# A change to a kernel

A Trainium2 kernel in Tile for eight cores. Each change is traced through the code before it is run; then its result is given, and at the end why.

## The inputs

From the reference program:

~~~python
D_MODEL = 1024
BATCH = 1
SEQ = 256
DEPTH = 2
ATTN_WIDTH = D_MODEL // 2
ATTN_HEAD_DIM = 64
ATTN_HEADS = ATTN_WIDTH // ATTN_HEAD_DIM
MOBA_BLOCK = 256
MOBA_TOPK = 3
Q_CHUNK = 128
SSD_INNER = D_MODEL // 2
SSD_HEAD_DIM = 64
SSD_HEADS = SSD_INNER // SSD_HEAD_DIM
SSD_GROUPS = 2
SSD_STATE = 128
SSD_CONV = 4
SSD_CHUNK = 256
SSD_CONV_CH = SSD_INNER + 2 * SSD_GROUPS * SSD_STATE
IN_COLS = 3 * ATTN_WIDTH + SSD_INNER + SSD_CONV_CH + SSD_HEADS
MIX_WIDTH = ATTN_WIDTH + SSD_INNER
CONF_KERNEL = 31
FFN_HIDDEN = -(-8 * D_MODEL // (3 * 256)) * 256
N_EVEN = (DEPTH + 1) // 2
N_ODD = DEPTH // 2
DN_ALPHA = (2 * DEPTH) ** 0.25
DN_BETA = (8 * DEPTH) ** -0.25
LN_EPS = 1e-5
RMS_EPS = 1e-5
kernel_name = 'moba_mamba2_conformer_deepnorm_hybrid'
_first_inputs = setup_float32
_narrow_inputs = setup_float32
~~~

The reference program's inputs, by name, type and shape, before any split over the cores:

~~~text
x: bfloat16 [1, 256, 1024]
mix_w_in: bfloat16 [1, 1024, 3080]
ssd_conv_w: bfloat16 [1, 4, 1024]
ssd_conv_b: bfloat16 [1, 1024]
ssd_dt_bias: bfloat16 [1, 8]
ssd_a_log: bfloat16 [1, 8]
ssd_d: bfloat16 [1, 8]
ssd_norm_w: bfloat16 [1, 512]
mix_w_out: bfloat16 [1, 1024, 1024]
conv_w_pw1: bfloat16 [1, 1024, 2048]
conv_b_pw1: bfloat16 [1, 2048]
conv_dw_w: bfloat16 [1, 31, 1024]
conv_dw_b: bfloat16 [1, 1024]
conv_ln_g: bfloat16 [1, 1024]
conv_ln_b: bfloat16 [1, 1024]
conv_w_pw2: bfloat16 [1, 1024, 1024]
conv_b_pw2: bfloat16 [1, 1024]
ffn_w_gate: bfloat16 [2, 1024, 2816]
ffn_w_up: bfloat16 [2, 1024, 2816]
ffn_w_down: bfloat16 [2, 2816, 1024]
ln_mix_g: bfloat16 [2, 1024]
ln_mix_b: bfloat16 [2, 1024]
ln_ffn_g: bfloat16 [2, 1024]
ln_ffn_b: bfloat16 [2, 1024]
~~~

## The kernel

This version passes the check below.

~~~python
import ml_dtypes
import numpy as np
import concourse.bass as bass
from concourse import mybir
AF = mybir.ActivationFunctionType
ALU = mybir.AluOpType
AX = mybir.AxisListType
BF = mybir.dt.bfloat16
F32 = mybir.dt.float32
ALL8 = ("core_a", "core_b", "hbm")
GROUPS = [list(range(8))]
ALPHA = 4 ** 0.25
EPS = 1e-5
NEG = -1e30
A_HI = 1.4140625
def input_shard_spec():
    return {
        "ssd_dt_bias": (None, ALL8),
        "ssd_a_log": (None, ALL8),
        "ssd_d": (None, ALL8),
        "conv_dw_w": (None, None, ALL8),
        "conv_dw_b": (None, ALL8),
        "ffn_w_gate": (None, None, ALL8),
        "ffn_w_up": (None, None, ALL8),
        "ffn_w_down": (None, ALL8, None),
    }
def _tables(nc):
    j = np.arange(256)
    slopes = np.stack([(2.0 ** (2 - h)) * j for h in range(8)]).astype(ml_dtypes.bfloat16)
    return nc.inline_tensor(slopes, name="k_slopes")
def kernel(tc, ins, outs):
    nc = tc.nc
    with tc.sbuf_pool(name="sb", bufs=1) as sb, tc.psum_pool(name="ps", bufs=1) as pp:
        with tc.manual_schedule():
            _body(tc, nc, ins, outs[0], sb, pp)
def _body(tc, nc, ins, out, sb, pp):
    pe, act, dve, pool, sp = nc.tensor, nc.scalar, nc.vector, nc.gpsimd, nc.sync
    t_slopes = _tables(nc)
    def S(name, shape, dtype=BF):
        return sb.tile(shape, dtype, name=name)
    def P(tag, shape, dtype=F32, name=None):
        return pp.tile(shape, dtype, name=name or tag, tag=tag)
    def acc(o, l, r, start=False, stop=False):
        pe.matmul(o, l, r, start=start, stop=stop, skip_group_check=True)
    w_in = ins["mix_w_in"]
    ones_m = S("ones_m", [128, 128])
    dve.memset(ones_m[:], 1.0 / 1024)
    warm_src = S("warm_src", [128, 256])
    dve.memset(warm_src[:], 0.0)
    zero_b = S("zero_b", [128, 128])
    dve.memset(zero_b[:], 0.0)
    zero_f = S("zero_f", [128, 128], F32)
    dve.memset(zero_f[:], 0.0)
    ones32 = S("ones32", [128, 128], F32)
    dve.memset(ones32[:], 1.0)
    ones_g = S("ones_g", [128, 128])
    dve.memset(ones_g[:], 1.0 / 256)
    eps_t = S("eps_t", [128, 2], F32)
    dve.memset(eps_t[:, 0:1], EPS)
    dve.memset(eps_t[:, 1:2], 1.0)
    q_aug = S("q_aug", [65, 256])
    k_aug = S("k_aug", [65, 256])
    dve.memset(q_aug[64:65, :], 0.125)
    cpad = S("cpad", [128, 259])
    dve.memset(cpad[:, 0:3], 0.0)
    hpad = S("hpad", [128, 286])
    dve.memset(hpad[:, 0:30], 0.0)
    pid_v = dve.partition_id()
    idblk = S("idblk", [128, 32])
    pwarm = P("p7", [128, 256], name="pwarm")
    def warm(n):
        for _ in range(n):
            pe.matmul(pwarm[:], ones_m[:], warm_src[:], start=True, stop=True)
    x_sb = S("x_sb", [128, 2, 1024])
    for t in range(2):
        sp.dma_start(out=x_sb[:, t, :], in_=ins["x"][0, t * 128 : (t + 1) * 128, :])
    pid = sp.partition_id()
    pid_a = act.partition_id()
    wq = S("wq", [128, 8, 5, 64])
    vd = S("vd", [128, 8, 65])
    SRC = {"q": 0, "k": 1, "v": 2, "z": 3, "xs": 4, "bc": 5}
    def load_seg(eng, p, dst, src):
        eng.dma_start(
            out=dst,
            in_=w_in[0, :, bass.ds(p * 64 + SRC[src] * 512, 64)].rearrange("(k p) c -> p k c", p=128),
        )
    act.dma_start(
        out=vd[:, :, 64:65],
        in_=w_in[0, :, bass.ds(pid_a + 3072, 1)].rearrange("(k p) c -> p k c", p=128),
    )
    load_seg(act, pid_a, wq[:, :, 0, :], "bc")
    load_seg(act, pid_a, wq[:, :, 1, :], "xs")
    act.preload_act_table_set("natural_log_exp_and_others")
    cvr = S("cvr", [5, 128])
    sp.dma_start(
        out=cvr[0:4, :].rearrange("k (a c) -> k a c", a=2),
        in_=ins["ssd_conv_w"][0].rearrange("k (a c) -> k a c", a=2)[:, :, bass.ds(pid * 64, 64)],
    )
    sp.dma_start(
        out=cvr[4:5, :].rearrange("k (a c) -> k a c", a=2),
        in_=ins["ssd_conv_b"].rearrange("k (a c) -> k a c", a=2)[:, :, bass.ds(pid * 64, 64)],
    )
    load_seg(sp, pid, wq[:, :, 2, :], "k")
    load_seg(sp, pid, wq[:, :, 3, :], "q")
    load_seg(sp, pid, wq[:, :, 4, :], "z")
    load_seg(sp, pid, vd[:, :, 0:64], "v")
    scal = S("scal", [128, 3])
    for i, nm in enumerate(("ssd_dt_bias", "ssd_a_log", "ssd_d")):
        pool.dma_start(out=scal[:, i : i + 1], in_=ins[nm][0, :].partition_broadcast(128))
    ident = S("ident", [128, 128])
    neg_a = S("neg_a", [128, 128])
    neg_s = S("neg_s", [128, 128])
    tri32 = S("tri32", [128, 128], F32)
    ident32 = S("ident32", [128, 128], F32)
    def select(dst, src, op, fill, step):
        pool.affine_select(dst[:], src[:], [[step, 128]], compare_op=op, fill=fill, base=0, channel_multiplier=-step)
    select(ident, zero_b, ALU.not_equal, 1.0, -1)
    pid_p = pool.partition_id()
    select(tri32, ones32, ALU.is_ge, 0.0, 1)
    select(ident32, zero_f, ALU.not_equal, 1.0, -1)
    select(neg_s, zero_b, ALU.is_ge, NEG, 1)
    pool.dma_start(out=k_aug[64:65, :], in_=t_slopes[bass.ds(pid_p, 1), :])
    select(neg_a, zero_b, ALU.is_ge, NEG, -1)
    for b in range(4):
        pool.tensor_copy(idblk[32 * b : 32 * b + 32, :], ident[32 * b : 32 * b + 32, 32 * b : 32 * b + 32])
    vecA = S("vecA", [40, 128])
    vecB = S("vecB", [59, 128])
    dww = S("dww", [31, 128])
    for c in (0, 64):
        sp.dma_start(out=vecA[32:40, c : c + 64], in_=ins["ssd_norm_w"][0, :].rearrange("(r p) -> r p", p=64))
    sp.dma_start(out=vecA[0:16, :], in_=ins["ln_mix_g"][:, :].rearrange("l (c p) -> (l c) p", p=128))
    sp.dma_start(out=vecA[16:32, :], in_=ins["ln_mix_b"][:, :].rearrange("l (c p) -> (l c) p", p=128))
    sp.dma_start(out=vecB[0:16, :], in_=ins["ln_ffn_g"][:, :].rearrange("l (c p) -> (l c) p", p=128))
    sp.dma_start(out=vecB[16:32, :], in_=ins["ln_ffn_b"][:, :].rearrange("l (c p) -> (l c) p", p=128))
    sp.dma_start(out=vecB[32:40, :], in_=ins["conv_ln_g"][0, :].rearrange("(c p) -> c p", p=128))
    sp.dma_start(out=vecB[40:48, :], in_=ins["conv_ln_b"][0, :].rearrange("(c p) -> c p", p=128))
    def late_vectors():
        yield sp.dma_start(out=vecB[48:56, :], in_=ins["conv_b_pw2"][0, :].rearrange("(c p) -> c p", p=128))
        yield sp.dma_start(out=vecB[56:57, :], in_=ins["conv_b_pw1"][:, bass.ds(pid * 128, 128)])
        yield sp.dma_start(out=vecB[57:58, :], in_=ins["conv_b_pw1"][:, bass.ds(pid * 128 + 1024, 128)])
        yield sp.dma_start(out=vecB[58:59, :], in_=ins["conv_dw_b"][:, :])
        yield sp.dma_start(out=dww[:], in_=ins["conv_dw_w"][0, :, :])
    wo = S("wo", [128, 8, 1024])
    wo_src = ins["mix_w_out"][0]
    wg = [S(f"wgu{l}", [128, 8, 2, 352]) for l in range(2)]
    wd = [S(f"wd{l}", [128, 3, 1024]) for l in range(2)]
    wp1 = S("wp1", [128, 8, 2, 128])
    wp2 = S("wp2", [128, 8, 1024])
    def load_wo(r0, r1):
        for half in range(2):
            yield sp.dma_start(
                out=wo[64 * half : 64 * half + 64, r0:r1, :],
                in_=wo_src[half * 512 + r0 * 64 : half * 512 + r1 * 64, :].rearrange("(r p) c -> p r c", p=64),
            )
    def load_gu(l, k0, k1):
        for i, nm in enumerate(("ffn_w_gate", "ffn_w_up")):
            yield sp.dma_start(
                out=wg[l][:, k0:k1, i, :],
                in_=ins[nm][l, k0 * 128 : k1 * 128, :].rearrange("(k p) c -> p k c", p=128),
            )
    def load_wd(l):
        yield sp.dma_start(out=wd[l][:, 0:2, :], in_=ins["ffn_w_down"][l, 0:256, :].rearrange("(m p) c -> p m c", p=128))
        yield sp.dma_start(out=wd[l][0:96, 2, :], in_=ins["ffn_w_down"][l, 256:352, :])
    def load_wp1():
        for i in range(2):
            yield sp.dma_start(
                out=wp1[:, :, i, :],
                in_=ins["conv_w_pw1"][0, :, bass.ds(pid * 128 + i * 1024, 128)].rearrange("(k p) c -> p k c", p=128),
            )
    def load_wp2(k0, k1):
        yield sp.dma_start(
            out=wp2[:, k0:k1, :],
            in_=ins["conv_w_pw2"][0, k0 * 128 : k1 * 128, :].rearrange("(k p) c -> p k c", p=128),
        )
    def after(trigger, *gens):
        for g in gens:
            for d in g:
                tc.add_manual_dep(
                    d.ins,
                    trigger.ins.name,
                    mybir.DependencyInfo(mybir.DependencyClass.Sync, mybir.DependencyReason.DATA),
                    reason="pace",
                )
    bcact = S("bcact", [128, 256])
    bcall = S("bcall", [64, 2048])
    src1 = S("src1", [128, 8, 32])
    m1 = S("m1", [128, 8, 32])
    CUTS = ((0, 2, 8), (0, 2, 4, 8), (0, 2, 8))
    xg = [
        [S(f"xg{i}{j}", [128, 8, (b - a) * 32]) for j, (a, b) in enumerate(zip(c[:-1], c[1:]))]
        for i, c in enumerate(CUTS)
    ]
    xo = [S(f"xo{i}", [128, 8, 32]) for i in range(3)]
    PIECES = ((0, 4), (4, 2), (6, 2))
    prs = [[S(f"prs{l}{h}", [128, 8, n, 32]) for h, (_, n) in enumerate(PIECES)] for l in range(2)]
    prd = [[S(f"prd{l}{h}", [128, 8, n * 32]) for h, (_, n) in enumerate(PIECES)] for l in range(2)]
    csrc = S("csrc", [128, 256])
    cdst = S("cdst", [128, 8, 32])
    fin = S("fin", [32, 1024])
    fing = [S(f"fing{h}", [32, 8, 512]) for h in range(2)]
    shared1 = [bcall, m1, *xg[0], *prd[0], *xg[1]]
    shared2 = [cdst, *xg[2], *prd[1], *fing]
    g_reg = pe.partition_id() // 4
    warm(8)
    xT = S("xT", [128, 8, 256])
    for t in range(2):
        for h in range(2):
            pt = P(f"p{2 * t + h}", [128, 4, 128], BF, name=f"xTp{t}{h}")
            for k in range(4):
                kk = h * 4 + k
                pe.transpose(pt[:, k, :], x_sb[:, t, kk * 128 : (kk + 1) * 128], ident[:])
            (act.copy if h else dve.tensor_copy)(xT[:, h * 4 : h * 4 + 4, t * 128 : (t + 1) * 128], pt[:])
    warm(3)
    cvT = S("cvT", [128, 5], F32)
    scal32 = S("scal32", [128, 3], F32)
    dve.tensor_copy(scal32[:], scal[:])
    cdiag = S("cdiag", [128, 4, 128])
    dI = S("dI", [128, 64])
    a_hi = S("a_hi", [128, 128])
    a_lo = S("a_lo", [128, 128])
    xTown = S("xTown", [128, 8, 32])
    pdt = P("p5", [128, 2], name="pdt")
    for t in range(2):
        for k in range(8):
            pe.matmul(pdt[:, t : t + 1], xT[:, k, t * 128 : (t + 1) * 128], vd[:, k, 64:65], start=k == 0, stop=k == 7)
    ptc = P("p4", [128, 5], BF, name="ptc")
    pe.transpose(ptc[0:64, :], cvr[:, 64:128], ident[0:5, 0:5])
    pe.transpose(ptc[64:128, :], cvr[:, 0:64], ident[0:5, 0:5])
    dtw = S("dtw", [128, 12], F32)
    negA = S("negA", [128, 1], F32)
    act.activation(negA[:], scal32[:, 1:2], AF.Exp)
    act.activation(dtw[:, 0:2], pdt[:], AF.Abs, bias=scal32[:, 0:1])
    act.activation(dtw[:, 2:4], dtw[:, 0:2], AF.Exp, scale=-1.0)
    act.activation(dtw[:, 4:6], dtw[:, 2:4], AF.Ln, bias=eps_t[:, 1:2])
    act.preload_act_table_set("silu_and_others")
    dve.tensor_copy(cvT[:], ptc[:])
    for k in range(2):
        dve.tensor_scalar(cdiag[:, k, :], ident[:], cvT[:, k : k + 1], None, ALU.mult)
    dve.tensor_scalar(dtw[:, 6:8], pdt[:], scal32[:, 0:1], 0.0, ALU.add, ALU.max)
    for k in range(2, 4):
        dve.tensor_scalar(cdiag[:, k, :], ident[:], cvT[:, k : k + 1], None, ALU.mult)
    dve.tensor_tensor(dtw[:, 8:10], dtw[:, 6:8], dtw[:, 4:6], ALU.add)
    dt = dtw[:, 8:10]
    nadt = S("nadt", [128, 2], F32)
    dve.tensor_scalar(nadt[:], dt, negA[:, 0:1], None, ALU.mult)
    pac = P("p4", [128, 2], name="pac")
    pbx = P("p6", [128, 256], name="pbx")
    for k in range(8):
        pe.matmul(pbx[:], wq[:, k, 0:2, :].rearrange("p a b -> p (a b)"), xT[:, k, :], start=k == 0, stop=k == 7)
    dve.tensor_copy(cpad[:, 3:259], pbx[:])
    warm(3)
    pcv = P("p0", [128, 256], name="pcv")
    for k in range(4):
        pe.matmul(pcv[:], cdiag[:, k, :], cpad[:, k : k + 256], start=k == 0, stop=k == 3)
    bc_silu = act.activation(bcact[:], pcv[:], AF.Silu, bias=cvT[:, 4:5])
    act.preload_act_table_set("exp_and_others")
    pkq = P("p1", [128, 256], name="pkq")
    for k in range(8):
        pe.matmul(pkq[:], wq[:, k, 2:4, :].rearrange("p a b -> p (a b)"), xT[:, k, :], start=k == 0, stop=k == 7)
    pe.matmul(pac[:, 0:1], tri32[:], nadt[:, 0:1], start=True, stop=True)
    pe.matmul(pac[:, 1:2], ones32[:], nadt[:, 0:1], start=True, stop=False)
    pe.matmul(pac[:, 1:2], tri32[:], nadt[:, 1:2], start=False, stop=True)
    pxs = P("p3", [128, 2, 64], BF, name="pxs")
    for t in range(2):
        pe.transpose(pxs[:, t, :], bcact[64:128, t * 128 : (t + 1) * 128], ident[64:128, 64:128])
    dve.tensor_scalar(dI[64:128, :], ident[64:128, 64:128], scal32[64:128, 2:3], None, ALU.mult)
    dve.tensor_copy(k_aug[0:64, :], pkq[0:64, :])
    dve.tensor_scalar(q_aug[0:64, :], pkq[64:128, :], 0.125, None, ALU.mult)
    acs = S("acs", [128, 2], F32)
    dve.tensor_copy(acs[:], pac[:])
    nacb = S("nacb", [128, 2, 128], F32)
    dve.tensor_scalar(nacb[:], acs[:].unsqueeze(2).to_broadcast([128, 2, 128]), -1.0, None, ALU.mult)
    pS = P("p2", [128, 384], name="pS")
    pe.matmul(pS[:, 0:128], ident[:], neg_a[:], start=True, stop=False)
    pe.matmul(pS[:, 0:128], q_aug[:, 0:128], k_aug[:, 0:128], start=False, stop=True)
    pe.matmul(pS[:, 256:384], ident[:], neg_a[:], start=True, stop=False)
    pe.matmul(pS[:, 256:384], q_aug[:, 128:256], k_aug[:, 128:256], start=False, stop=True)
    pe.matmul(pS[:, 128:256], q_aug[:, 128:256], k_aug[:, 0:128], start=True, stop=True)
    pD = P("p4", [128, 384], name="pD")
    pe.matmul(pD[:, 0:128], nacb[:, 0, :], ident32[:], start=True, stop=False)
    pe.matmul(pD[:, 0:128], ident[:], neg_s[:], start=False, stop=True)
    pe.matmul(pD[:, 128:256], nacb[:, 1, :], ident32[:], start=True, stop=True)
    pe.matmul(pD[:, 256:384], nacb[:, 1, :], ident32[:], start=True, stop=False)
    pe.matmul(pD[:, 256:384], ident[:], neg_s[:], start=False, stop=True)
    pz = P("p6", [128, 256], name="pz")
    for k in range(8):
        pe.matmul(pz[64:128, :], wq[:, k, 4, :], xT[:, k, :], start=k == 0, stop=k == 7)
    nmx = S("nmx", [128, 2], F32)
    dve.reduce_max(nmx[:, 0:1], pS[:, 0:128], axis=AX.X, negate=True)
    dve.reduce_max(nmx[:, 1:2], pS[:, 128:384], axis=AX.X, negate=True)
    xst = S("xst", [128, 2, 64])
    for t in range(2):
        dve.tensor_scalar(xst[:, t, :], pxs[:, t, :], dt[:, t : t + 1], None, ALU.mult)
    v_sb = S("v_sb", [128, 2, 64])
    pr = S("pr", [128, 384])
    sm = S("sm", [128, 2], F32)
    dec = S("dec", [128, 384])
    act.activation(pr[:, 0:128], pS[:, 0:128], AF.Exp, bias=nmx[:, 0:1], accum_out=sm[:, 0:1])
    act.activation(pr[:, 128:384], pS[:, 128:384], AF.Exp, bias=nmx[:, 1:2], accum_out=sm[:, 1:2])
    act.activation(dec[:, 0:256], pD[:, 0:256], AF.Exp, bias=acs[:, 0:1])
    act.activation(dec[:, 256:384], pD[:, 256:384], AF.Exp, bias=acs[:, 1:2])
    zt = S("zt", [128, 256])
    zh = S("zh", [128, 256])
    zs = S("zs", [128, 256])
    act.activation(zt[64:128, :], pz[64:128, :], AF.Tanh, scale=0.5)
    act.activation(zh[64:128, :], pz[64:128, :], AF.Copy, scale=0.5)
    pv = P("p5", [128, 2, 64], name="pv")
    rs = S("rs", [128, 2], F32)
    prn = S("prn", [128, 384])
    pT = P("p2", [128, 384], BF, name="pT")
    pts = S("pts", [128, 384])
    src1f = src1[:].rearrange("p s t -> p (s t)")
    def collective(shared, n):
        return tc.collective(replica_groups=GROUPS, shared_outs=[t[:] for t in shared], sems=n)
    cur = {}
    def send(dst, src, acq, **kw):
        cc = cur["cc"]
        s = cc.sems[cur["i"]]
        cur["i"] += 1
        inc = cc.remote_dma_broadcast_einops(dst, src, remote_sem=s, **kw)
        cc.wait_inc(s, inc, acquire=[acq])
        return cc.last_trigger
    def allgather(dst, src, acq):
        return send(dst, src, acq, repeat="R p f -> S p R f")
    def alltoall(dst, src, acq):
        return send(dst, src, acq, rearrange="R p S f -> S p R f")
    with collective(shared1, 10) as cc:
        cur.update(cc=cc, i=0)
        allgather(bcall[:].rearrange("p (r f) -> p r f", r=8), bcact[0:64, :], bcall[:])
        after(bc_silu, load_wo(0, 2), load_wo(2, 4), load_wo(4, 6))
        pcb = P("p0", [128, 384], name="pcb")
        for i in range(2):
            pe.matmul(
                pcb[:, 0:256],
                bcall[:, bass.ds(g_reg * 512 + i * 256, 128)],
                bcall[:, bass.ds(g_reg * 512 + 1024 + i * 256, 256)],
                start=i == 0,
                stop=i == 1,
            )
        for i in range(2):
            pe.matmul(
                pcb[:, 256:384],
                bcall[:, bass.ds(g_reg * 512 + i * 256 + 128, 128)],
                bcall[:, bass.ds(g_reg * 512 + 1024 + i * 256 + 128, 128)],
                start=i == 0,
                stop=i == 1,
            )
        for t in range(2):
            for k in range(8):
                pe.matmul(pv[:, t, :], xT[:, k, t * 128 : (t + 1) * 128], vd[:, k, 0:64], start=k == 0, stop=k == 7)
        act.copy(v_sb[:], pv[:])
        act.preload_act_table_set("natural_log_exp_and_others")
        dve.reciprocal(rs[:, 0:1], sm[:, 0:1])
        dve.reciprocal(rs[:, 1:2], sm[:, 1:2])
        dve.tensor_scalar(prn[:, 0:128], pr[:, 0:128], rs[:, 0:1], None, ALU.mult)
        pn = dve.tensor_scalar(prn[:, 128:384], pr[:, 128:384], rs[:, 1:2], None, ALU.mult)
        for i in range(3):
            pe.transpose(pT[:, i * 128 : (i + 1) * 128], prn[:, i * 128 : (i + 1) * 128], ident[:])
        G = S("G", [128, 384])
        dve.tensor_tensor(G[:, 0:256], dec[:, 0:256], pcb[:, 0:256], ALU.mult)
        dve.tensor_tensor(G[:, 256:384], dec[:, 256:384], pcb[:, 256:384], ALU.mult)
        py = P("p1", [128, 256], name="py")
        acc(py[64:128, :], dI[64:128, :], bcact[64:128, :], start=True)
        acc(py[64:128, 0:128], xst[:, 0, :], G[:, 0:128], stop=True)
        acc(py[64:128, 128:256], xst[:, 0, :], G[:, 128:256])
        acc(py[64:128, 128:256], xst[:, 1, :], G[:, 256:384], stop=True)
        dve.tensor_copy(pts[:], pT[:])
        dve.scalar_tensor_tensor(zs[64:128, :], zt[64:128, :], 1.0, zh[64:128, :], ALU.add, ALU.mult)
        dve.tensor_tensor(src1f[64:128, :], py[64:128, :], zs[64:128, :], ALU.mult)
        pO = P("p3", [64, 256], name="pO")
        pe.matmul(pO[:, 0:128], v_sb[:, 0, :], pts[:, 0:128], start=True, stop=True)
        pe.matmul(pO[:, 128:256], v_sb[:, 0, :], pts[:, 128:256], start=True, stop=False)
        pe.matmul(pO[:, 128:256], v_sb[:, 1, :], pts[:, 256:384], start=False, stop=True)
        dve.tensor_copy(src1f[0:64, :], pO[:])
        alltoall(m1[:], src1[:], m1[:])
        after(pn, load_wo(6, 8), load_gu(0, 0, 4))
        vTa = S("vTa", [128, 40])
        pta = P("p4", [128, 40], BF, name="pta")
        pe.transpose(pta[:], vecA[:], ident[0:40, 0:40])
        warm(6)
        dve.tensor_copy(vTa[:], pta[:])
        def expand(eng, nm, ap):
            t = S(nm, [128, 8, 32])
            (eng.tensor_copy if eng is dve else eng.copy)(t[:], ap.unsqueeze(2).to_broadcast([128, 8, 32]))
            return t
        nwx = expand(dve, "nwx", vTa[:, 32:40])
        dve.tensor_scalar(a_hi[:], ident[:], A_HI, None, ALU.mult)
        dve.tensor_scalar(a_lo[:], ident[:], ALPHA - A_HI, None, ALU.mult)
        dve.tensor_copy(xTown[:], xT[:, :, bass.ds(pid_v * 32, 32)])
        def residual(parts, xres):
            for ap, c0, n in parts:
                acc(ap, a_hi[:], xres[:, c0 : c0 + n, :], start=True)
                acc(ap, a_lo[:], xres[:, c0 : c0 + n, :])
        def two_banks(t0, t1, nm):
            return [(P(t, [128, 4, 32], name=f"{nm}{i}")[:], 4 * i, 4) for i, t in enumerate((t0, t1))]
        sq = S("sq", [128, 8, 32])
        act.activation(sq[64:128], m1[64:128], AF.Square)
        mw = S("mw", [128, 8, 32])
        dve.tensor_tensor(mw[64:128], m1[64:128], nwx[64:128], ALU.mult)
        pms = P("p5", [128, 2, 32], name="pms")
        po = two_banks("p6", "p0", "po1")
        residual(po, xTown)
        for r in range(8):
            pe.matmul(
                pms[:, r // 4, :], ones_g[64:128, :], sq[64:128, r, :],
                start=r % 4 == 0, stop=r % 4 == 3,
            )
        warm(4)
        lnt = S("lnt", [128, 2, 32], F32)
        rst = S("rst", [128, 2, 32])
        act.activation(lnt[64:128], pms[64:128], AF.Ln, bias=eps_t[64:128, 0:1])
        act.activation(rst[64:128], lnt[64:128], AF.Exp, scale=-0.5)
        ga = expand(dve, "ga", vTa[:, 0:8])
        rmsd = dve.tensor_tensor(
            m1[64:128].rearrange("p (g r) t -> p g r t", g=2),
            mw[64:128].rearrange("p (g r) t -> p g r t", g=2),
            rst[64:128].unsqueeze(2).to_broadcast([64, 2, 4, 32]),
            ALU.mult,
        )
        ba = expand(dve, "ba", vTa[:, 16:24])
        def linear_tok(parts, w, rhs):
            def mm(r, c):
                ap, c0, _ = parts[c // 4]
                acc(ap[:, c - c0, :], w[:, r, c * 128 : (c + 1) * 128], rhs[:, r, :], stop=r == 7)
            for r in range(4):
                for c in range(8):
                    mm(r, c)
            for h in range(2):
                for r in range(4, 8):
                    for c in range(4 * h, 4 * h + 4):
                        mm(r, c)
        def bc_t(ap, n):
            return ap.unsqueeze(1).to_broadcast([128, n, 32])
        def layer_norm(nm, parts, gx, bx, dst, tags, warms, after_exp=None, cuts=(0, 4, 8), on_piece=None):
            s2 = S(f"s2{nm}", [128, 8, 32])
            pm = P(tags[0], [128, 32], name=f"pm{nm}")
            pq = P(tags[1], [128, 32], name=f"pq{nm}")
            if nm == "c":
                ub = parts
                act.activation(s2[:], ub[:], AF.Square)
                spans = [(0, 8)]
            else:
                ub = S(f"ub{nm}", [128, 8, 32])
                spans = [(c0, n) for _, c0, n in parts]
            for i, (c0, n) in enumerate(spans):
                if nm != "c":
                    dve.tensor_copy(ub[:, c0 : c0 + n, :], parts[i][0])
                    act.activation(s2[:, c0 : c0 + n, :], parts[i][0], AF.Square)
            for i, (c0, n) in enumerate(spans):
                for k in range(c0, c0 + n):
                    acc(pm[:], ones_m[:], ub[:, k, :], start=k == 0, stop=k == 7)
                for k in range(c0, c0 + n):
                    acc(pq[:], ones_m[:], s2[:, k, :], start=k == 0, stop=k == 7)
            warm(warms)
            mb = S(f"mb{nm}", [128, 32])
            ms = S(f"ms{nm}", [128, 32], F32)
            vr = S(f"vr{nm}", [128, 32], F32)
            rstd = S(f"rstd{nm}", [128, 32])
            v = S(f"v{nm}", [128, 8, 32])
            act.activation(ms[:], pm[:], AF.Square)
            act.copy(mb[:], pm[:])
            dve.tensor_tensor(vr[:], pq[:], ms[:], ALU.subtract)
            dve.tensor_tensor(v[:, 0:4], ub[:, 0:4], bc_t(mb[:], 4), ALU.subtract)
            dve.tensor_scalar(vr[:], vr[:], 0.0, EPS, ALU.max, ALU.add)
            dve.tensor_tensor(v[:, 4:8], ub[:, 4:8], bc_t(mb[:], 4), ALU.subtract)
            act.activation(vr[:], vr[:], AF.Ln)
            act.activation(rstd[:], vr[:], AF.Exp, scale=-0.5)
            if after_exp:
                act.preload_act_table_set(after_exp)
            dve.tensor_tensor(v[:], v[:], gx[:], ALU.mult)
            last = []
            pieces = list(zip(cuts[:-1], cuts[1:]))
            def scale(a, b):
                dve.tensor_tensor(v[:, a:b], v[:, a:b], bc_t(rstd[:], b - a), ALU.mult)
            scale(*pieces[0])
            for i, (a, b) in enumerate(pieces):
                if i + 1 < len(pieces):
                    scale(*pieces[i + 1])
                last.append(dve.tensor_tensor(dst[:, a:b], v[:, a:b], bx[:, a:b], ALU.add))
                if on_piece:
                    on_piece(i, a, b)
            return last
        def gather(i):
            def piece(j, a, b):
                t = xg[i][j]
                allgather(t[:], xo[i][:, a:b, :].rearrange("p c t -> p (c t)"), t[:])
            return piece
        def gathered(i):
            def chunk(k):
                j = max(j for j, a in enumerate(CUTS[i][:-1]) if a <= k)
                n = CUTS[i][j + 1] - CUTS[i][j]
                return xg[i][j][:].rearrange("p r (c t) -> p r c t", c=n)[:, :, k - CUTS[i][j], :]
            return chunk
        after(rmsd, load_gu(0, 4, 8))
        linear_tok(po, wo, m1)
        done = layer_norm(
            "a", po, ga, ba, xo[0], ("p1", "p2"), 12, after_exp="silu_and_others", cuts=CUTS[0], on_piece=gather(0)
        )
        after(done[0], late_vectors(), load_wd(0), load_wp1())
        warm(8)
        vTb = S("vTb", [128, 59])
        vT = S("vT", [128, 3], F32)
        dwT = S("dwT", [128, 31])
        dblk = S("dblk", [128, 31, 32])
        ex = {}
        def prep_vectors():
            ptv = P("p0", [128, 59], BF, name="ptv")
            pe.transpose(ptv[:], vecB[:], ident[0:59, 0:59])
            ptd = P("p6", [128, 31], BF, name="ptd")
            pe.transpose(ptd[:], dww[:], ident[0:31, 0:31])
            dve.tensor_copy(vTb[:], ptv[:])
            dve.tensor_copy(vT[:], ptv[:, 56:59])
            dve.tensor_copy(dwT[:], ptd[:])
        def prep_expand(group):
            for eng, nm, ap in group:
                ex[nm] = expand(eng, nm, ap)
        def ffn(l, xk, xown, nm, extra):
            pgu = [P(f"p{3 + m}", [128, 2, 256], name=f"pgu{nm}{m}") for m in range(3)]
            h = S(f"h{nm}", [128, 3, 256])
            sg = S(f"sg{nm}", [128, 3, 256])
            MM = (128, 128, 96)
            def gu(m, i, k):
                acc(
                    pgu[m][0 : MM[m], i, :], wg[l][:, k, i, m * 128 : m * 128 + MM[m]], xk(k),
                    start=k == 0 and i == 0, stop=k == 7,
                )
            for m in range(3):
                for i in range(2):
                    for k in range(2):
                        gu(m, i, k)
            if extra:
                prep_vectors()
                prep_expand(((dve, "gb", vTb[:, 0:8]), (dve, "bb", vTb[:, 16:24]), (act, "gc", vTb[:, 32:40])))
            for m in range(3):
                for i in range(2):
                    for k in range(2, 8):
                        gu(m, i, k)
                mm = MM[m]
                act.activation(sg[0:mm, m, :], pgu[m][0:mm, 0, :], AF.Silu)
                dve.tensor_tensor(h[0:mm, m, :], sg[0:mm, m, :], pgu[m][0:mm, 1, :], ALU.mult)
                if extra and m == 0:
                    prep_expand(((act, "bc", vTb[:, 40:48]), (dve, "pb", vTb[:, 48:56])))
                if extra and m == 1:
                    prep_expand(((act, "gd", vTa[:, 8:16]), (dve, "bd", vTa[:, 24:32])))
            act.preload_act_table_set("natural_log_exp_and_others")
            pd = {}
            for tag, cs in (("p6", (0, 1)), ("p0", (2, 3)), ("p3", (4,)), ("p4", (5,)), ("p5", (6,)), ("p6", (7,))):
                t = P(tag, [128, len(cs), 8, 32], name=f"pd{nm}{cs[0]}")
                for j, c in enumerate(cs):
                    pd[c] = (t, j)
            def down(c, m):
                t, j = pd[c]
                acc(
                    t[:, j, :, :], wd[l][0 : MM[m], m, c * 128 : (c + 1) * 128], h[0 : MM[m], m, :],
                    start=m == 0 and j == 0, stop=m == 2,
                )
            def evac(c, eng):
                t, _ = pd[c]
                p = 0 if c < 4 else 1 if c < 6 else 2
                c0 = c - PIECES[p][0]
                n = 2 if c < 4 else 1
                f = act.copy if eng is act else dve.tensor_copy
                return f(prs[l][p][:, :, c0 : c0 + n, :].rearrange("p s c t -> p c s t"), t[:])
            def ship(p):
                alltoall(prd[l][p][:], prs[l][p][:].rearrange("p s c t -> p s (c t)"), prd[l][p][:])
            for c in range(4):
                for m in range(2):
                    down(c, m)
            pout = [(P("p1", [128, 4, 32], name=f"pout{nm}0")[:], 0, 4), (P("p2", [128, 2, 32], name=f"pout{nm}1")[:], 4, 2)]
            for c in range(4):
                down(c, 2)
            evac(0, dve)
            evac(2, act)
            ship(0)
            for c in (4, 5):
                for m in range(3):
                    down(c, m)
            evac(4, dve)
            evac(5, act)
            ship(1)
            for c in (6, 7):
                for m in range(3):
                    down(c, m)
            last = evac(6, dve)
            evac(7, act)
            ship(2)
            pout.append((P("p0", [128, 2, 32], name=f"pout{nm}2")[:], 6, 2))
            residual(pout, xown)
            warm(3)
            for p, (ap, c0, n) in enumerate(pout):
                for r in range(8):
                    acc(ap.rearrange("p c t -> p (c t)"), ident[:], prd[l][p][:, r, :], stop=r == 7)
            return pout, last
        po, trig = ffn(0, gathered(0), xo[0], "f", True)
        after(trig, load_wp2(0, 2), load_wp2(2, 4))
        done = layer_norm(
            "b", po, ex["gb"], ex["bb"], xo[1], ("p3", "p4"), 12, after_exp="sigmoid_and_others", cuts=CUTS[1], on_piece=gather(1)
        )
        after(done[-1], load_wp2(4, 6), load_wp2(6, 8), load_gu(1, 0, 4))
        dve.tensor_tensor(
            dblk[:],
            idblk[:].unsqueeze(1).to_broadcast([128, 31, 32]),
            dwT[:].unsqueeze(2).to_broadcast([128, 31, 32]),
            ALU.mult,
        )
        prep_expand(((dve, "ge", vTb[:, 8:16]), (dve, "be", vTb[:, 24:32])))
        warm(8)
        xk = gathered(1)
        pvg = [P(f"p{5 + i}", [128, 256], name=f"pvg{i}") for i in range(2)]
        for k0, k1 in ((0, 2), (2, 4), (4, 8)):
            for i in (1, 0):
                for k in range(k0, k1):
                    acc(pvg[i][:], wp1[:, k, i, :], xk(k), start=k == 0, stop=k == 7)
    with collective(shared2, 8) as cc:
        cur.update(cc=cc, i=0)
        sgm = S("sgm", [128, 256])
        act.activation(sgm[:], pvg[1][:], AF.Sigmoid, bias=vT[:, 1:2])
        act.preload_act_table_set("natural_log_exp_and_others")
        dve.scalar_tensor_tensor(hpad[:, 30:286], pvg[0][:], vT[:, 0:1], sgm[:], ALU.add, ALU.mult)
        warm(4)
        pb = [P(f"p{b}", [128, 256], name=f"pb{b}") for b in range(4)]
        for t in range(8):
            for b in range(4):
                for d in range(4):
                    tap = 4 * t + d
                    if tap < 31:
                        pe.matmul(
                            pb[b][32 * d : 32 * d + 32, :], dblk[32 * b : 32 * b + 32, tap, :],
                            hpad[32 * b : 32 * b + 32, tap : tap + 256],
                            start=t == 0, stop=tap + 4 >= 31, skip_group_check=True, tile_position=(32 * b, 32 * d),
                        )
        pbs = S("pbs", [128, 4, 256])
        for b in range(4):
            (act.copy if b % 2 else dve.tensor_copy)(pbs[:, b, :], pb[b][:])
        pdw = P("p4", [128, 256], name="pdw")
        warm(2)
        for b in range(4):
            pe.matmul(
                pdw[32 * b : 32 * b + 32, :], idblk[:], pbs[:, b, :],
                start=True, stop=True, skip_group_check=True, tile_position=(0, 32 * b),
            )
        cs = act.activation(csrc[:], pdw[:], AF.Identity, bias=vT[:, 2:3])
        alltoall(cdst[:], csrc[:].rearrange("p (s t) -> p s t", s=8), cdst[:])
        after(cs, load_gu(1, 4, 8), load_wd(1))
        po = two_banks("p5", "p6", "po2")
        residual(po, xo[1])
        for ap, c0, n in po:
            acc(ap, ident[:], ex["pb"][:, c0 : c0 + n, :])
        warm(8)
        hn = S("hn", [128, 8, 32])
        hs = S("hs", [128, 8, 32])
        def silu_half(i, a, b):
            act.activation(hs[:, a:b], hn[:, a:b], AF.Silu)
        layer_norm("c", cdst, ex["gc"], ex["bc"], hn, ("p0", "p1"), 10, after_exp="silu_and_others", on_piece=silu_half)
        act.preload_act_table_set("natural_log_exp_and_others")
        linear_tok(po, wp2, hs)
        layer_norm(
            "d", po, ex["gd"], ex["bd"], xo[2], ("p2", "p3"), 12, after_exp="silu_and_others", cuts=CUTS[2], on_piece=gather(2)
        )
        warm(8)
        po, trig = ffn(1, gathered(2), xo[2], "g", False)
        x4 = S("x4", [128, 8, 32])
        pf = [P(t, [32, 4, 128], BF, name=f"pf{i}") for i, t in enumerate(("p5", "p6"))]
        layer_norm("e", po, ex["ge"], ex["be"], x4, ("p3", "p4"), 12)
        for i in range(2):
            for c in range(4):
                pe.transpose(pf[i][:, c, :], x4[:, 4 * i + c, :], ident[:])
            (act.copy if i else dve.tensor_copy)(
                fin[:, i * 512 : i * 512 + 512], pf[i][:].rearrange("p c f -> p (c f)")
            )
            allgather(fing[i][:], fin[:, i * 512 : i * 512 + 512], fing[i][:])
    for i in range(2):
        sp.dma_start(
            out=out[0, :, i * 512 : (i + 1) * 512].rearrange("(r t) c -> t r c", r=8), in_=fing[i][:]
        )
~~~

## The check

Each version is built for the chip and then run in the instruction-level simulator with its race detector on. The run must end, and the outputs must be finite and agree with the reference within bounds. A version can fail by a data race, a semaphore race, a deadlock, NaN or inf, wrong values, a read of memory that it has not written, or a refusal by the build. The simulator fills memory that was never written with NaN and refuses most reads of bytes that still belong to an earlier tile. Tile gives a tile its slot at its first write; tiles of one tag take their slots in the order in which the code first writes them, while other ready work may be reordered; a deadlock over slots is found when the kernel is built. The race detector takes semaphore waits and drains, with what follows from them, as order. Queue order serves between TensorE's matmuls and transposes, except in the row-tile case below; on another engine it does not order a compute instruction's write after an earlier compute instruction's read, whatever the distance. It also counts as data races, when nothing orders them, two engines on one PSUM bank and 32-partition quadrant, reads included; two matmuls from different row tiles of one tiling mode into one bank and quadrant; and two Pool instructions in which different Q7 cores both read or both write the same 16 partitions, the cores being counted from each operand's start partition. A wait on an engine's compute instruction covers its earlier compute instructions. Most reads of SBUF or PSUM bytes last written under another tensor's name are refused, padding included.

## Change 1, to the kernel above

~~~diff
--- before.py
+++ after.py
@@ -263,7 +263,7 @@
     pxs = P("p3", [128, 2, 64], BF, name="pxs")
     for t in range(2):
         pe.transpose(pxs[:, t, :], bcact[64:128, t * 128 : (t + 1) * 128], ident[64:128, 64:128])
-    dve.tensor_scalar(dI[64:128, :], ident[64:128, 64:128], scal32[64:128, 2:3], None, ALU.mult)
+    dve.tensor_scalar(dI[64:128, :], ident[64:128, 64:128], scal32[64:128, 2:3], 0.5, ALU.mult, ALU.mult)
     dve.tensor_copy(k_aug[0:64, :], pkq[0:64, :])
     dve.tensor_scalar(q_aug[0:64, :], pkq[64:128, :], 0.125, None, ALU.mult)
     acs = S("acs", [128, 2], F32)
@@ -276,6 +276,7 @@
     pe.matmul(pS[:, 256:384], ident[:], neg_a[:], start=True, stop=False)
     pe.matmul(pS[:, 256:384], q_aug[:, 128:256], k_aug[:, 128:256], start=False, stop=True)
     pe.matmul(pS[:, 128:256], q_aug[:, 128:256], k_aug[:, 0:128], start=True, stop=True)
+    pv = P("p5", [128, 2, 64], name="pv")
     pD = P("p4", [128, 384], name="pD")
     pe.matmul(pD[:, 0:128], nacb[:, 0, :], ident32[:], start=True, stop=False)
     pe.matmul(pD[:, 0:128], ident[:], neg_s[:], start=False, stop=True)
@@ -283,14 +284,12 @@
     pe.matmul(pD[:, 256:384], nacb[:, 1, :], ident32[:], start=True, stop=False)
     pe.matmul(pD[:, 256:384], ident[:], neg_s[:], start=False, stop=True)
     pz = P("p6", [128, 256], name="pz")
-    for k in range(8):
-        pe.matmul(pz[64:128, :], wq[:, k, 4, :], xT[:, k, :], start=k == 0, stop=k == 7)
     nmx = S("nmx", [128, 2], F32)
     dve.reduce_max(nmx[:, 0:1], pS[:, 0:128], axis=AX.X, negate=True)
     dve.reduce_max(nmx[:, 1:2], pS[:, 128:384], axis=AX.X, negate=True)
     xst = S("xst", [128, 2, 64])
     for t in range(2):
-        dve.tensor_scalar(xst[:, t, :], pxs[:, t, :], dt[:, t : t + 1], None, ALU.mult)
+        dve.tensor_scalar(xst[:, t, :], pxs[:, t, :], dt[:, t : t + 1], 0.5, ALU.mult, ALU.mult)
     v_sb = S("v_sb", [128, 2, 64])
     pr = S("pr", [128, 384])
     sm = S("sm", [128, 2], F32)
@@ -300,11 +299,7 @@
     act.activation(dec[:, 0:256], pD[:, 0:256], AF.Exp, bias=acs[:, 0:1])
     act.activation(dec[:, 256:384], pD[:, 256:384], AF.Exp, bias=acs[:, 1:2])
     zt = S("zt", [128, 256])
-    zh = S("zh", [128, 256])
     zs = S("zs", [128, 256])
-    act.activation(zt[64:128, :], pz[64:128, :], AF.Tanh, scale=0.5)
-    act.activation(zh[64:128, :], pz[64:128, :], AF.Copy, scale=0.5)
-    pv = P("p5", [128, 2, 64], name="pv")
     rs = S("rs", [128, 2], F32)
     prn = S("prn", [128, 384])
     pT = P("p2", [128, 384], BF, name="pT")
@@ -345,17 +340,19 @@
                 start=i == 0,
                 stop=i == 1,
             )
+        for k in range(8):
+            pe.matmul(pz[64:128, :], wq[:, k, 4, :], xT[:, k, :], start=k == 0, stop=k == 7)
+        act.activation(zt[64:128, :], pz[64:128, :], AF.Tanh, scale=0.5)
+        dve.reciprocal(rs[:, 0:1], sm[:, 0:1])
+        dve.reciprocal(rs[:, 1:2], sm[:, 1:2])
+        dve.tensor_scalar(prn[:, 0:128], pr[:, 0:128], rs[:, 0:1], None, ALU.mult)
+        dve.tensor_scalar(prn[:, 128:384], pr[:, 128:384], rs[:, 1:2], None, ALU.mult)
+        for i in range(3):
+            pe.transpose(pT[:, i * 128 : (i + 1) * 128], prn[:, i * 128 : (i + 1) * 128], ident[:])
         for t in range(2):
             for k in range(8):
                 pe.matmul(pv[:, t, :], xT[:, k, t * 128 : (t + 1) * 128], vd[:, k, 0:64], start=k == 0, stop=k == 7)
         act.copy(v_sb[:], pv[:])
-        act.preload_act_table_set("natural_log_exp_and_others")
-        dve.reciprocal(rs[:, 0:1], sm[:, 0:1])
-        dve.reciprocal(rs[:, 1:2], sm[:, 1:2])
-        dve.tensor_scalar(prn[:, 0:128], pr[:, 0:128], rs[:, 0:1], None, ALU.mult)
-        pn = dve.tensor_scalar(prn[:, 128:384], pr[:, 128:384], rs[:, 1:2], None, ALU.mult)
-        for i in range(3):
-            pe.transpose(pT[:, i * 128 : (i + 1) * 128], prn[:, i * 128 : (i + 1) * 128], ident[:])
         G = S("G", [128, 384])
         dve.tensor_tensor(G[:, 0:256], dec[:, 0:256], pcb[:, 0:256], ALU.mult)
         dve.tensor_tensor(G[:, 256:384], dec[:, 256:384], pcb[:, 256:384], ALU.mult)
@@ -365,19 +362,20 @@
         acc(py[64:128, 128:256], xst[:, 0, :], G[:, 128:256])
         acc(py[64:128, 128:256], xst[:, 1, :], G[:, 256:384], stop=True)
         dve.tensor_copy(pts[:], pT[:])
-        dve.scalar_tensor_tensor(zs[64:128, :], zt[64:128, :], 1.0, zh[64:128, :], ALU.add, ALU.mult)
+        zs_i = dve.scalar_tensor_tensor(zs[64:128, :], zt[64:128, :], 1.0, pz[64:128, :], ALU.add, ALU.mult)
         dve.tensor_tensor(src1f[64:128, :], py[64:128, :], zs[64:128, :], ALU.mult)
         pO = P("p3", [64, 256], name="pO")
         pe.matmul(pO[:, 0:128], v_sb[:, 0, :], pts[:, 0:128], start=True, stop=True)
         pe.matmul(pO[:, 128:256], v_sb[:, 0, :], pts[:, 128:256], start=True, stop=False)
         pe.matmul(pO[:, 128:256], v_sb[:, 1, :], pts[:, 256:384], start=False, stop=True)
-        dve.tensor_copy(src1f[0:64, :], pO[:])
+        act.copy(src1f[0:64, :], pO[:])
+        act.preload_act_table_set("natural_log_exp_and_others")
         alltoall(m1[:], src1[:], m1[:])
-        after(pn, load_wo(6, 8), load_gu(0, 0, 4))
+        after(zs_i, load_wo(6, 8), load_gu(0, 0, 4), load_gu(0, 4, 8))
         vTa = S("vTa", [128, 40])
         pta = P("p4", [128, 40], BF, name="pta")
         pe.transpose(pta[:], vecA[:], ident[0:40, 0:40])
-        warm(6)
+        warm(10)
         dve.tensor_copy(vTa[:], pta[:])
         def expand(eng, nm, ap):
             t = S(nm, [128, 8, 32])
@@ -396,28 +394,53 @@
         sq = S("sq", [128, 8, 32])
         act.activation(sq[64:128], m1[64:128], AF.Square)
         mw = S("mw", [128, 8, 32])
-        dve.tensor_tensor(mw[64:128], m1[64:128], nwx[64:128], ALU.mult)
+        for r in (0, 4):
+            dve.tensor_tensor(mw[64:128, r : r + 4], m1[64:128, r : r + 4], nwx[64:128, r : r + 4], ALU.mult)
+        ga = expand(dve, "ga", vTa[:, 0:8])
+        ba = expand(dve, "ba", vTa[:, 16:24])
         pms = P("p5", [128, 2, 32], name="pms")
         po = two_banks("p6", "p0", "po1")
         residual(po, xTown)
-        for r in range(8):
-            pe.matmul(
-                pms[:, r // 4, :], ones_g[64:128, :], sq[64:128, r, :],
-                start=r % 4 == 0, stop=r % 4 == 3,
-            )
-        warm(4)
+        py0 = P("p1", [128, 8, 32], name="py0")
+        py1 = [P(t, [128, 4, 32], name=f"py1{t}") for t in ("p2", "p3")]
+        order = [(r, c) for r in range(4) for c in range(8)]
+        order += [(r, c) for h in range(2) for r in range(4, 8) for c in range(4 * h, 4 * h + 4)]
+        def attn_part(r, c):
+            ap, c0, _ = po[c // 4]
+            acc(ap[:, c - c0, :], wo[0:64, r, c * 128 : (c + 1) * 128], m1[0:64, r, :])
+        def y_part(r, c):
+            dst = py0[:, c, :] if r < 4 else py1[c // 4][:, c % 4, :]
+            acc(
+                dst, wo[64:128, r, c * 128 : (c + 1) * 128], mw[64:128, r, :],
+                start=r % 4 == 0 and c == (0 if r < 4 else c // 4 * 4), stop=r % 4 == 3,
+            )
+        for i in range(64 + 8):
+            if i < 64:
+                attn_part(*order[i])
+            if i >= 8:
+                y_part(*order[i - 8])
+            if i == 20:
+                for r in range(8):
+                    pe.matmul(
+                        pms[:, r // 4, :], ones_g[64:128, :], sq[64:128, r, :],
+                        start=r % 4 == 0, stop=r % 4 == 3,
+                    )
         lnt = S("lnt", [128, 2, 32], F32)
         rst = S("rst", [128, 2, 32])
-        act.activation(lnt[64:128], pms[64:128], AF.Ln, bias=eps_t[64:128, 0:1])
-        act.activation(rst[64:128], lnt[64:128], AF.Exp, scale=-0.5)
-        ga = expand(dve, "ga", vTa[:, 0:8])
-        rmsd = dve.tensor_tensor(
-            m1[64:128].rearrange("p (g r) t -> p g r t", g=2),
-            mw[64:128].rearrange("p (g r) t -> p g r t", g=2),
-            rst[64:128].unsqueeze(2).to_broadcast([64, 2, 4, 32]),
-            ALU.mult,
-        )
-        ba = expand(dve, "ba", vTa[:, 16:24])
+        act.activation(lnt[:], pms[:], AF.Ln, bias=eps_t[:, 0:1])
+        act.activation(rst[:], lnt[:], AF.Exp, scale=-0.5)
+        t0 = S("t0", [128, 8, 32])
+        t1 = S("t1", [128, 8, 32])
+        def bc_t(ap, n):
+            return ap.unsqueeze(1).to_broadcast([128, n, 32])
+        y0_i = dve.tensor_tensor(t0[:], py0[:], bc_t(rst[:, 0, :], 8), ALU.mult)
+        after(y0_i, late_vectors())
+        for h in range(2):
+            dve.tensor_tensor(t1[:, 4 * h : 4 * h + 4], py1[h][:], bc_t(rst[:, 1, :], 4), ALU.mult)
+        for h, (ap, c0, n) in enumerate(po):
+            acc(ap, ident[:], t0[:, c0 : c0 + n, :])
+        for h, (ap, c0, n) in enumerate(po):
+            acc(ap, ident[:], t1[:, c0 : c0 + n, :], stop=True)
         def linear_tok(parts, w, rhs):
             def mm(r, c):
                 ap, c0, _ = parts[c // 4]
@@ -429,8 +452,6 @@
                 for r in range(4, 8):
                     for c in range(4 * h, 4 * h + 4):
                         mm(r, c)
-        def bc_t(ap, n):
-            return ap.unsqueeze(1).to_broadcast([128, n, 32])
         def layer_norm(nm, parts, gx, bx, dst, tags, warms, after_exp=None, cuts=(0, 4, 8), on_piece=None):
             s2 = S(f"s2{nm}", [128, 8, 32])
             pm = P(tags[0], [128, 32], name=f"pm{nm}")
@@ -491,12 +512,10 @@
                 n = CUTS[i][j + 1] - CUTS[i][j]
                 return xg[i][j][:].rearrange("p r (c t) -> p r c t", c=n)[:, :, k - CUTS[i][j], :]
             return chunk
-        after(rmsd, load_gu(0, 4, 8))
-        linear_tok(po, wo, m1)
         done = layer_norm(
-            "a", po, ga, ba, xo[0], ("p1", "p2"), 12, after_exp="silu_and_others", cuts=CUTS[0], on_piece=gather(0)
+            "a", po, ga, ba, xo[0], ("p4", "p1"), 12, after_exp="silu_and_others", cuts=CUTS[0], on_piece=gather(0)
         )
-        after(done[0], late_vectors(), load_wd(0), load_wp1())
+        after(done[0], load_wd(0), load_wp1())
         warm(8)
         vTb = S("vTb", [128, 59])
         vT = S("vT", [128, 3], F32)
@@ -528,9 +547,6 @@
                 for i in range(2):
                     for k in range(2):
                         gu(m, i, k)
-            if extra:
-                prep_vectors()
-                prep_expand(((dve, "gb", vTb[:, 0:8]), (dve, "bb", vTb[:, 16:24]), (act, "gc", vTb[:, 32:40])))
             for m in range(3):
                 for i in range(2):
                     for k in range(2, 8):
@@ -539,6 +555,8 @@
                 act.activation(sg[0:mm, m, :], pgu[m][0:mm, 0, :], AF.Silu)
                 dve.tensor_tensor(h[0:mm, m, :], sg[0:mm, m, :], pgu[m][0:mm, 1, :], ALU.mult)
                 if extra and m == 0:
+                    prep_vectors()
+                    prep_expand(((dve, "gb", vTb[:, 0:8]), (dve, "bb", vTb[:, 16:24]), (act, "gc", vTb[:, 32:40])))
                     prep_expand(((act, "bc", vTb[:, 40:48]), (dve, "pb", vTb[:, 48:56])))
                 if extra and m == 1:
                     prep_expand(((act, "gd", vTa[:, 8:16]), (dve, "bd", vTa[:, 24:32])))
~~~

### Trace

1. Hunks in order.
 - `dI` and `xst` gain a second scalar 0.5 (`ALU.mult, ALU.mult`).
 - The `pv` tile() call (p5) moves up. The `pz` matmuls (p6) and the Tanh into `zt` move into the collective. `zh` is removed.
 - Reciprocals, `prn` and the `pT` transposes (p2) come before `pv`. The table preload comes after a new `act.copy(src1f[0:64, :], pO[:])` (p3).
 - `zs_i` reads `pz` from PSUM and becomes the trigger for wo(6,8), gu(0,0,4) and gu(0,4,8). `warm(6)` becomes `warm(10)`.
 - The RMS scale moves after the projection: `attn_part` goes to p6/p0, `y_part` to p1 (`py0`) and p2/p3 (`py1`), `pms` stays on p5; `t0` and `t1` are new. `bc_t` moves up.
 - `late_vectors` follows `y0_i`. Layer norm "a" uses p4/p1. `prep_vectors` moves to after m == 0.

2. Is the halving preserved? Before, zs = (tanh+1)·0.5z. Now zs = (tanh+1)·z, while `py` sums `dI`·x, `xst[0]`·G and `xst[1]`·G. Each of those terms carries 0.5 exactly once. The printed code reads `dI` and `xst` only in the four `acc(py...)` lines. The argument order matches `dve.tensor_scalar(dtw[:, 6:8], pdt[:], scal32[:, 0:1], 0.0, ALU.add, ALU.max)`. The gated product is unchanged.

3. Is `zs_i` legal? Its in0 is `zt[64:128]` in SBUF and its in1 is `pz[64:128]` in PSUM. The Trainium skill's PSUM page allows VectorE one tensor input from PSUM, and this is one. ACT also reads bank p6 on quadrants 2 and 3 for the Tanh. Could the two reads collide? `zs_i` consumes `zt`, the output of that Tanh, so the reads are ordered by data.

4. Can the reordered engines block one another?
 - PE: pcb, pz, pT (needs prn), pv, py (needs G), pO (needs v_sb and pts).
 - DVE: reciprocals (need `sm`, from ACT earlier), prn, G (needs pcb), pts (needs pT), zs (needs zt), src1 (needs py).
 - ACT: zt (needs pz), v_sb (needs pv), the src1f copy (needs pO).
 Every edge points to something issued earlier in program order, so there is no cycle. pT's slot needs pS read by the reductions and the `pr` Exps, all earlier.

5. `src1f` now has two writers: DVE on partitions 64–127 and ACT on 0–63. `alltoall(m1[:], src1[:], m1[:])` reads the whole tile through tracked access, so both writers are dependencies. Tanh runs under exp_and_others, which contains tanh; `preload_act_table_set("natural_log_exp_and_others")` now follows the copies and precedes the Ln.

6. Slots per tag, by first write:
 - p1: py, py0, pq"a".
 - p2: pT, py1p2, then pout.
 - p3: pO, py1p3, pgu f0.
 - p4: pD, pta, pm"a", pgu f1.
 - p5: pv, pms, pgu f2.
 - p6: pz, po[0], ptd.
 - p0: pcb, po[1], ptv.
 Is a slot requested before its holder's last reader? py0 waits for the src1 multiply; py1p3 waits for the ACT copy of pO; pq"a" waits for `t0`, and its matmuls also need `s2`, which needs po after the t0 matmuls. pgu f0 waits for the t1 half 1. All of those readers come earlier.

7. Loop `for i in range(64 + 8)`. At i=0 only attn (0,0) runs. At i=8: attn (1,0), then y (0,0) with start = True. At i=9, y (0,1) has start False, and its columns' bits were cleared by the whole-bank start, so it overwrites. At i=16, y (1,0) adds. At i=20 the eight `pms` matmuls run. At i=39, y is order[31] = (3,7), stop. At i=40, y is (4,0) with start for p2. At i=44 it is (5,0), which adds. At i=56 it is order[48] = (4,4): `c // 4 * 4` = 4, so p3 starts. At i=71 it is (7,7), the last. Every (r,c) occurs once, and each bank's start is its first matmul.

8. Do different row tiles share a bank? `attn_part` has K=64 at row 0 and writes p6/p0; `y_part` has K=64 at row 64 and writes p1/p2/p3; `pms` at row 64 writes p5. In po the other writers are `residual` and the two `ident` matmuls, with K=128, which is another tiling mode. No bank receives both 64-row tiles within one tile's life. On p1, the earlier `py` matmul from `dI[64:128]` is at row 64 too, and its DVE reader intervenes. The rows-0 transpose `ptv` (K=59) enters p0 only after po's readers.

9. Is the late scale the same algebra? Heads r 0–3 form group 0 and r 4–7 group 1. `py0` sums r 0–3 with unscaled `mw`, and `t0` multiplies by `rst[:, 0, :]` per token; `py1` uses `rst[:, 1, :]`. The output partitions are now features, so rst is needed on all 128. `ones_g[64:128, :]` has 128 columns, so `pms` is written on 128 partitions, and `eps_t[:, 0:1]` is set on all of them. `lnt[:]` and `rst[:]` therefore read only written bytes. The products leave in bf16 and are added into fp32 po by `ident`; rounding moves slightly, comparably to the previous bf16 m1.

10. Unwritten reads: `mw[64:128]` is filled by the two r slices, `t0` whole, `t1` by halves h=0,1. `m1[0:64]` arrives by the alltoall. po keeps `residual`'s start, then attn, t0 and t1 add. `bc_t` is defined before its first call. No live use of `zh`, `pn` or `rmsd` remains.

11. DMA triggers: gu(0,4,8) appears once. `y0_i` precedes `late_vectors`; `ptv` and `ptd` need vecB and dww later in program order. In `ffn`, prep now follows the m=0 gate; `ex["gb"]` and the rest are still made before layer norm "b". Both ptd and ptv are written before the `pd` tiles on p6 and p0, as tag order requires. Collective one still sends 1+1+2+3+3 = 10 for 10 semaphores. SBUF grows by t0 plus t1 less zh, 512 bytes per partition.

12. Weighing: no certain or possible fault was found. The riskiest new access is the interleave of 64-row tiles at rows 0 and 64; it is closed by `dst = py0[:, c, :] if r < 4 else py1[c // 4][:, c % 4, :]`, which keeps them in separate banks. The residual risk is tolerance in the reassociated RMS path. The forecast is a pass.

Verdict before the run: it passes the check (chance of passing: 87 in 100).

### Result

The version passed the check.

## Why change 1 passed

A near version read memory that it had not written, or went out of bounds:

~~~text
concourse.bass_interp.WorkerFailure: Worker process crashed during simulation: 1 (exit code 1), 3 (exit code 1), 4 (exit code 1), 5 (exit code 1), 6 (exit code 1), 7 (exit code 1), 8 (exit code 1)
Worker 1 raised RuntimeError: Attempt to read data for psum tensor pv_357 (id: 14) accessed memory that's potentially conflicting with
- pdt_272 (line 42, id: 6)
(The other workers' errors are in this exception's `raised`, and on stderr.)
~~~

From that version to this one:

~~~diff
--- before.py
+++ after.py
@@ -344,5 +344,4 @@
             pe.matmul(pz[64:128, :], wq[:, k, 4, :], xT[:, k, :], start=k == 0, stop=k == 7)
         act.activation(zt[64:128, :], pz[64:128, :], AF.Tanh, scale=0.5)
-        act.copy(v_sb[:], pv[:])
         dve.reciprocal(rs[:, 0:1], sm[:, 0:1])
         dve.reciprocal(rs[:, 1:2], sm[:, 1:2])
@@ -354,4 +353,5 @@
             for k in range(8):
                 pe.matmul(pv[:, t, :], xT[:, k, t * 128 : (t + 1) * 128], vd[:, k, 0:64], start=k == 0, stop=k == 7)
+        act.copy(v_sb[:], pv[:])
         G = S("G", [128, 384])
         dve.tensor_tensor(G[:, 0:256], dec[:, 0:256], pcb[:, 0:256], ALU.mult)
~~~

The change rewrites the order around `pv` without changing its shape or tag: the `pv = P("p5", ...)` call moves earlier, and the reciprocals, `prn` and `pT` transposes go in front of its matmuls. The tile() call gives no slot; only the first write does. Tag p5 earlier held `pdt`, so a read of `pv` before its matmuls would meet `pdt`'s bytes.

In this version the loop `pe.matmul(pv[:, t, :], xT[:, k, ...], vd[:, k, 0:64], start=k == 0, stop=k == 7)` still stands before `act.copy(v_sb[:], pv[:])`. Its two trips of eight matmuls fill both 64-column halves on 128 partitions, so the copy reads only written `pv` data, and `pO` then reads `v_sb`.

The near version placed that copy right after the Tanh, ahead of the matmuls. Its message names exactly that pair: a read of `pv_357` conflicting with `pdt_272`. The two hunks do nothing but move the copy back below the loop. The deciding rules come from the check: a slot is given at first write, and most reads of bytes belonging to an earlier tile, the ACT copy's here among them, are refused. The pass shows nothing about the chip, where the kernel was not run.

The trace in hindsight. The forecast rested on several closed risks; the point that the near version exposes is closed in step 4, which places `pv` on PE before "v_sb (needs pv)" on ACT and notes that every edge points to something issued earlier. Step 10, on unwritten reads, does not list `pv`, and step 12 names the 64-row tiles as the riskiest access instead. The result settles, for the simulator, the tolerance doubt of step 12 and the bank separation of step 8. The recounts hold: 10 sends, 512 bytes of SBUF growth, and starts at i=8, 40 and 56.

To carry over. When a PSUM tile's tile() call or its matmuls are moved, check that every read of the tile still follows, in code order, the matmuls that first write it, because an earlier tile of the same tag owns those bytes until then.
